# A change to a kernel

A Trainium2 kernel in Tile for eight cores. Each change is traced through the code before it is run; then its result is given, and at the end why.

## The inputs

From the reference program:

~~~python
D_MODEL = 1024
BATCH = 1
SEQ = 2048
DEPTH = 1
HEAD_DIM = 64
A_Q_HEADS = 8
A_KV_HEADS = 2
A_GROUP = A_Q_HEADS // A_KV_HEADS
B_HEADS = 4
B_V_DIM = 2 * HEAD_DIM
A_Q = A_Q_HEADS * HEAD_DIM
A_KV = A_KV_HEADS * HEAD_DIM
B_QK = B_HEADS * 2 * HEAD_DIM
B_V = B_HEADS * B_V_DIM
MIX_WIDTH = A_Q + B_V
IN_WIDTH = A_Q + 2 * A_KV + 2 * B_QK + B_V
D_FF = 4 * D_MODEL
GRID_W = 64
ROPE_THETA = 10000.0
REL_BUCKETS = 32
REL_MAX_DIST = 128
Q_BLOCK = 128
EPS = 1e-6
kernel_name = "hymba_style_gqa_diffattn_encoder_layer"
_drawn_inputs = setup_float32
def setup_float32(seed: int = 0) -> dict:
    key = jax.random.key(0)
    ks = jax.random.split(key, 20)
    f32 = jnp.float32
    nrm = lambda k, shape, s: jax.random.normal(k, shape, f32) * s
    return {
        "x": nrm(ks[0], (BATCH, SEQ, D_MODEL), 1.0),
        "attn_norm_g": 1.0 + nrm(ks[1], (DEPTH, D_MODEL), 0.05),
        "w_in": nrm(ks[2], (DEPTH, D_MODEL, IN_WIDTH), D_MODEL ** -0.5),
        "a_q_norm_g": 1.0 + nrm(ks[3], (DEPTH, HEAD_DIM), 0.05),
        "a_k_norm_g": 1.0 + nrm(ks[4], (DEPTH, HEAD_DIM), 0.05),
        "b_q_norm_g": 1.0 + nrm(ks[5], (DEPTH, HEAD_DIM), 0.05),
        "b_k_norm_g": 1.0 + nrm(ks[6], (DEPTH, HEAD_DIM), 0.05),
        "lambda_q1": nrm(ks[7], (DEPTH, HEAD_DIM), 0.1),
        "lambda_k1": nrm(ks[8], (DEPTH, HEAD_DIM), 0.1),
        "lambda_q2": nrm(ks[9], (DEPTH, HEAD_DIM), 0.1),
        "lambda_k2": nrm(ks[10], (DEPTH, HEAD_DIM), 0.1),
        "b_subln_g": 1.0 + nrm(ks[11], (DEPTH, B_V_DIM), 0.05),
        "rel_bias": nrm(ks[12], (REL_BUCKETS, B_HEADS), 0.5),
        "w_out": nrm(ks[13], (DEPTH, MIX_WIDTH, D_MODEL), MIX_WIDTH ** -0.5),
        "mlp_norm_g": 1.0 + nrm(ks[14], (DEPTH, D_MODEL), 0.05),
        "w_up": nrm(ks[15], (DEPTH, D_MODEL, D_FF), D_MODEL ** -0.5),
        "w_down": nrm(ks[16], (DEPTH, D_FF, D_MODEL), D_FF ** -0.5),
    }
def setup_float32(seed=0):
    import zlib
    import numpy as np
    out = dict(_drawn_inputs(seed))
    spreads = {}
    factors = {'a_q_norm_g': 8.0,
     'a_k_norm_g': 8.0,
     'lambda_k1': 23.44,
     'lambda_q2': 31.866,
     'lambda_k2': 53.156,
     'lambda_q1': 8.0}
    for name, (base, spread) in spreads.items():
        noise = np.random.default_rng([zlib.crc32(name.encode()), seed]).standard_normal(out[name].shape)
        drawn = base * np.exp(spread * noise) if base else spread * noise
        out[name] = __import__('jax').numpy.asarray(drawn.astype(out[name].dtype))
    for name, factor in factors.items():
        out[name] = (out[name] * factor).astype(out[name].dtype)
    return out
def setup_inputs():
    return {k: jnp.asarray(v).astype(jnp.bfloat16) for k, v in setup_float32(0).items()}
~~~

## The kernel

This version passes the check below. Parts that the changes do not touch are left out, as marked.

~~~python
import math
from contextlib import ExitStack
import numpy as np
import ml_dtypes
import concourse.bass as bass
from concourse import mybir
F32 = mybir.dt.float32
BF = mybir.dt.bfloat16
FH = mybir.dt.float16
ACT = mybir.ActivationFunctionType
ALU = mybir.AluOpType
AX = mybir.AxisListType
EPS = 1e-6
LAMBDA_INIT = 0.8 - 0.6 * math.exp(0.0)
GROUPS = [list(range(8))]
def input_shard_spec():
    return {"x": (None, ("core_a", "core_b", "hbm"), None)}
def _rope_tables():
    half = 32
    inv = (1.0 / (np.float32(10000.0) ** (np.arange(0, half, 2, dtype=np.float32) / np.float32(half)))).astype(np.float32)
    pos = np.arange(2048)
    ar = (pos // 64).astype(np.float32)[:, None] * inv[None, :]
    ac = (pos % 64).astype(np.float32)[:, None] * inv[None, :]
    cr, sr, cc, sc = np.cos(ar), np.sin(ar), np.cos(ac), np.sin(ac)
    c = np.concatenate([cr, cr, cc, cc], axis=1)
    s = np.concatenate([-sr, sr, -sc, sc], axis=1)
    return np.concatenate([c, s], axis=1).astype(np.float32)
def _bucket(rel):
    n = np.abs(rel)
    edges = np.array([12, 16, 23, 32, 46, 64, 91])
    large = 8 + (n[..., None] >= edges).sum(-1)
    return (rel > 0) * 16 + np.where(n < 8, n, np.minimum(large, 15))
def _bias_tables():
    t = np.zeros((8, 32, 1032), np.float32)
    for r in range(8):
        left, right = (r + 7) % 8, (r + 1) % 8
        x = np.concatenate([
            1793 + np.arange(512),
            1793 - (left - r) * 256 + np.arange(256),
            2049 - (right - r) * 256 + np.arange(256),
            2048 - 256 * (np.arange(8) - r),
        ])
        b = _bucket(2048 - x)
        t[r, b, np.arange(1032)] = 1.0
    return t.reshape(256, 1032).astype(ml_dtypes.bfloat16)
def _consts():
    c = np.zeros((128, 256), np.float32)
    c[:, 0:128] = np.eye(128)
    c[:, 128:256] = np.eye(128)[::-1]
    return c.astype(ml_dtypes.bfloat16)
# ... lines 51 to 57 stand in the diff
    rope_d = nc.inline_tensor(_rope_tables(), name="rope_tab")
    oneh_d = nc.inline_tensor(_bias_tables(), name="bias_onehot")
    cons_d = nc.inline_tensor(_consts(), name="const_mats")
    w_d = nc.dram_tensor("bias_line", [4, 1024], BF)
    es = ExitStack()
    P0 = es.enter_context(tc.sbuf_pool(name="P0", bufs=1))
    Ws = ExitStack()
    W = Ws.enter_context(tc.sbuf_pool(name="W", bufs=1, side="right"))
    KVs = ExitStack()
    KV = KVs.enter_context(tc.sbuf_pool(name="KV", bufs=1))
    INs = ExitStack()
    IN = INs.enter_context(tc.sbuf_pool(name="IN", bufs=1, side="right"))
    TM = INs.enter_context(tc.sbuf_pool(name="TM", bufs=1, side="right"))
    PS = es.enter_context(tc.psum_pool(name="PS", bufs=3))
    def b2(name, dt=F32):
        return PS.tile([128, 2, 512] if dt == F32 else [128, 2, 1024], dt, name=name, tag="b2")
    def po(name, dt=F32):
# ... lines 75 to 81 stand in the diff
    cons = P0.tile([128, 256], BF, name="cons")
    gT = IN.tile([16, 128], BF, name="gT")
    w_kva = IN.tile([128, 8, 256], BF, name="w_kva")
    w_qa = IN.tile([128, 8, 512], BF, name="w_qa")
    w_kb = IN.tile([128, 8, 512], BF, name="w_kb")
    w_vb = IN.tile([128, 8, 512], BF, name="w_vb")
    w_qb = IN.tile([128, 8, 512], BF, name="w_qb")
    rope = IN.tile([128, 2, 128], F32, name="rope")
    oneh = IN.tile([32, 1032], BF, name="oneh")
    gb = KV.tile([128, 2, 64], BF, name="gb")
    g2 = KV.tile([128, 2], BF, name="g2")
    lamv = KV.tile([128, 4, 64], BF, name="lamv")
    subg = KV.tile([128, 128], BF, name="subg")
# ... lines 95 to 125 stand in the diff
    nc.vector.tensor_copy(out=identh[:], in_=ident)
    onesc = P0.tile([128, 1], BF, name="onesc")
    nc.vector.memset(onesc[:], 1.0)
    recvA = KV.tile([128, 8, 516], FH, name="recvA")
    recvB = KV.tile([128, 8, 2056], BF, name="recvB")
    sendA = IN.tile([128, 516], FH, name="sendA")
    sendB = IN.tile([128, 2056], BF, name="sendB")
    vA_s = sendA[:, 256:516].bitcast(BF).rearrange("p (t k e) -> p t k e", t=2, k=2)
# ... lines 134 to 139 stand in the diff
        h = pool.tile([128, n], F32, name="rsq_h", tag=tag + "h")
        nc.vector.tensor_scalar(out=h[:], in0=a[:], scalar1=-0.5, scalar2=None, op0=ALU.mult)
        y = pool.tile([128, n], F32, name="rsq_y", tag=tag + "y")
        nc.vector.tensor_scalar(
            out=y[:].bitcast(I32), in0=a[:].bitcast(I32), scalar1=-0.5, scalar2=1597463007.0, op0=ALU.mult, op1=ALU.add
        )
        t = pool.tile([128, n], F32, name="rsq_t", tag=tag + "t")
        for _ in range(2):
            nc.vector.tensor_tensor(out=t[:], in0=y[:], in1=y[:], op=ALU.mult)
            nc.vector.tensor_tensor(out=t[:], in0=t[:], in1=h[:], op=ALU.mult)
            nc.vector.scalar_tensor_tensor(out=y[:], in0=t[:], scalar=1.5, in1=y[:], op0=ALU.add, op1=ALU.mult)
        return y
    gcol = P0.tile([128, 16], F32, name="gcol")
    pg = po("pg", BF)
# ... lines 154 to 166 stand in the diff
                ps[:, c // 4, (c % 4) * 128:(c % 4 + 1) * 128], lhsT=x_sb[:, tb, c * 128:(c + 1) * 128], rhs=dg[:],
# ... lines 168 to 173 stand in the diff
                in1=gcol[:, q * 4:q * 4 + 4].unsqueeze(2).to_broadcast([128, 4, 128]),
                op=ALU.mult,
# ... lines 176 to 196 stand in the diff
            for c in range(8):
                nc.tensor.matmul(
# ... lines 199 to 223 stand in the diff
            )
            xw = xn[:, tb].rearrange("p n (a b c) -> p n a b c", a=2, b=2)
            tv = t2[:, tb].rearrange("p n (a b c) -> p n a b c", a=2, b=2)
            sv = tab[:, tb, 1, :].rearrange("p (a b c) -> p a b c", a=2, b=2)
            for b in range(2):
                nc.vector.tensor_tensor(
                    out=tv[:, :, :, b, :],
                    in0=xw[:, :, :, 1 - b, :],
# ... lines 232 to 249 stand in the diff
        tb, ch = u // 4, u % 4
        if ch == 0:
            mps[j, tb] = PA.tile([128, 2, 4], F32, name="mp", tag="mp")
        mp = mps[j, tb]
        ps = b2("ps_mx")
        for kk in range(2):
            nc.tensor.matmul(
                ps[:, kk, :],
                lhsT=qpair[kk * 64:(kk + 1) * 64, j, tb * 128:(tb + 1) * 128],
                rhs=recvA[kk * 64:(kk + 1) * 64, ch * 2:ch * 2 + 2, 0:256],
                start=True,
                stop=True,
            )
        nc.vector.tensor_reduce(out=mp[:, :, ch], in_=ps[:], axis=AX.X, op=ALU.max)
        if ch == 3:
            nc.vector.tensor_reduce(out=mpad[:, tb, 64:66], in_=mp[:], axis=AX.X, op=ALU.max)
    def a_aug(j):
        ps = b2("ps_mt")
        for tb in range(2):
            nc.tensor.matmul(
                ps[0:66, 0, tb * 128:(tb + 1) * 128], lhsT=mpad[:, tb, :], rhs=ident, start=True, stop=True
            )
        nc.vector.tensor_scalar(
            out=qaug[64:66, :, :].rearrange("p (k j) q -> p k j q", k=2)[:, :, j, :],
# ... lines 274 to 284 stand in the diff
            nc.tensor.transpose(tp[:, 0, tb * 128:(tb + 1) * 128], kr[:, tb].rearrange("p n d -> p (n d)"), identh[:])
# ... lines 286 to 357 stand in the diff
        nc.tensor.matmul(ps[0:4, i, :], lhsT=rb[:], rhs=oneh[:, i * 512:(i + 1) * 512], start=True, stop=True)
    nc.scalar.copy(out=wl[:], in_=ps[0:4].rearrange("p a b -> p (a b)"))
    nc.sync.dma_start(out=w_d[:, :], in_=wl[:])
    hk = IN.tile([128, 4, 640], BF, name="hk")
    def hankel(start, n):
        v = w_d[:, bass.ds(start, n)]
        return bass.AP(v.tensor, v.offset, [[1, 128], [1024, 4], [1, n]])
    nc.sync.dma_start(out=hk[:, :, 0:384], in_=hankel(0, 384))
    nc.sync.dma_start(out=hk[:, :, 384:512], in_=hankel(512, 128))
# ... lines 367 to 380 stand in the diff
        nc.vector.tensor_scalar(out=ncf[:, h, 0:1], in0=rb0[:, h:h + 1], scalar1=-1.0, scalar2=None, op0=ALU.mult)
        nc.vector.tensor_scalar(
            out=ncf[:, h, 1:3], in0=ps[:, 0, 127:129], scalar1=-1.0, scalar2=None, op0=ALU.mult
        )
        nc.scalar.activation(out=ebias[:, h, 0:256], in_=ps[:, 1, 128:384], func=ACT.Exp, bias=ncf[:, h, 0:1])
# ... lines 386 to 391 stand in the diff
    def load_up(pool, i, gate=True):
        t = pool.tile([128, 8, 1024], BF, name="w_up_sb%d" % i)
        if gate:
            nc.gpsimd.tensor_copy(out=t[0:1, 0, 0:1], in_=recvB[0:1, 0, 0:1])
        nc.sync.dma_start(out=t[:], in_=w_up[:, :, i * 1024:(i + 1) * 1024])
        w_up_sb[i] = t
    w_out_sb = W.tile([128, 8, 1024], BF, name="w_out_sb")
    nc.gpsimd.tensor_copy(out=w_out_sb[0:1, 0, 0:1], in_=recvB[0:1, 0, 0:1])
    nc.sync.dma_start(out=w_out_sb[:], in_=ins["w_out"][0].rearrange("(c p) n -> p c n", p=128))
    Us = ExitStack()
    U = Us.enter_context(tc.sbuf_pool(name="U", bufs=1, side="right", reuse_waits="tile"))
    load_up(U, 0)
    load_up(U, 1)
    ATs = ExitStack()
    PB = ATs.enter_context(tc.sbuf_pool(name="PB", bufs=2, side="right", reuse_waits="tile"))
    AT = ATs.enter_context(tc.sbuf_pool(name="AT", bufs=1, side="right", reuse_waits="tile"))
    mixed = P0.tile([128, 2, 1024], BF, name="mixed")
    mixA = mixed[:, :, 0:512].rearrange("p t (k j e) -> p t k j e", k=2, j=4)
    pid_v = nc.vector.partition_id()
# ... lines 411 to 418 stand in the diff
            ptB[h] = PB.tile([128, 8, 2, 2, 256], BF, name="ptB", tag="ptB")
        pt = ptB[h]
        st = b2("stB")
        for kt in range(2):
            for c in range(2):
                nc.tensor.matmul(
                    st[:, c, kt * 256:(kt + 1) * 256],
                    lhsT=recvB[c * 64:(c + 1) * 64, s, h * 256 + kt * 128:h * 256 + kt * 128 + 128],
                    rhs=qbT[c * 64:(c + 1) * 64, h, :],
                    start=True,
                    stop=True,
                )
        nc.scalar.activation(
            out=pt[:, s, :, :, :].rearrange("p c k q -> p (c k q)"),
            in_=st[:].rearrange("p c q -> p (c q)"),
            func=ACT.Exp,
            bias=cfar[:, h, s:s + 1],
        )
    def b_fix(h):
        pt = ptB[h]
        def fix(sl, kt0, kt1, q0, q1, e0, e1):
            a = pt[:, bass.ds(sl, 1), :, kt0:kt1, q0:q1].rearrange("p s c k q -> p (s c) (k q)")
            e = ebias[:, h, e0:e1].unsqueeze(1).to_broadcast([128, 2, e1 - e0])
            nc.vector.tensor_tensor(out=a, in0=a, in1=e, op=ALU.mult)
        fix(s_mid, 0, 2, 0, 256, 0, 512)
# ... lines 444 to 451 stand in the diff
        started.add(key)
    def b_pv(h, s, o):
        pt = ptB[h]
        for kt in range(2):
            vofs = 1024 + kt * 516 + h * 129
            for i in range(4):
                bank, ofs = (0, i * 129) if i < 3 else (1, 0)
                acc(
                    o, bank, o[:, bank, ofs:ofs + 129], pt[:, s, i // 2, kt, (i % 2) * 128:(i % 2 + 1) * 128],
                    recvB[:, s, vofs:vofs + 129], s == 7 and kt == 1,
                )
    osBs = {}
    def b_evac(h, o):
        os_ = PA.tile([128, 4, 129], F32, name="osB", tag="osB", bufs=1)
        nc.vector.tensor_copy(out=os_[:, 0:3, :], in_=o[:, 0, 0:387].rearrange("p (i e) -> p i e", i=3))
        nc.vector.tensor_copy(out=os_[:, 3, :], in_=o[:, 1, 0:129])
        osBs[h] = os_
    def b_post(h):
        os_ = osBs[h]
        r = PA.tile([128, 4], F32, name="rB", tag="rB")
        nc.vector.reciprocal(out=r[:], in_=os_[:, :, 128])
        nc.vector.tensor_scalar(out=r[:, 2:4], in0=r[:, 2:4], scalar1=neglam[:], scalar2=None, op0=ALU.mult)
        ob = PA.tile([128, 2, 128], F32, name="obB", tag="obB", bufs=1)
        for qb in range(2):
            t = PA.tile([128, 128], F32, name="tB", tag="tB")
            nc.vector.tensor_scalar(out=t[:], in0=os_[:, qb, 0:128], scalar1=r[:, qb:qb + 1], scalar2=None, op0=ALU.mult)
            nc.vector.scalar_tensor_tensor(
                out=ob[:, qb, :], in0=os_[:, 2 + qb, 0:128], scalar=r[:, 2 + qb:3 + qb], in1=t[:], op0=ALU.mult, op1=ALU.add
            )
        yc = PA.tile([128, 2, 128], F32, name="ycB", tag="ycB", bufs=1)
        nc.vector.tensor_scalar(out=yc[:], in0=ob[:], scalar1=-(2.0 ** 72), scalar2=2.0 ** 72, op0=ALU.max, op1=ALU.min)
        sq = PA.tile([128, 2, 128], F32, name="sqB", tag="sqB", bufs=1)
        nc.vector.scalar_tensor_tensor(out=sq[:], in0=yc[:], scalar=2.0 ** -64, in1=yc[:], op0=ALU.mult, op1=ALU.mult)
        ss = PA.tile([128, 2], F32, name="ssB", tag="ssB")
        nc.vector.tensor_reduce(out=ss[:], in_=sq[:], axis=AX.X, op=ALU.add)
        fin = PA.tile([128, 2], F32, name="finB", tag="finB")
        nc.vector.tensor_scalar(
            out=fin[:], in0=ss[:], scalar1=2.0 ** 64, scalar2=1.0 - LAMBDA_INIT, op0=ALU.is_lt, op1=ALU.mult
        )
        ms = PA.tile([128, 2], F32, name="msB", tag="msB")
# ... lines 492 to 498 stand in the diff
                out=mixed[:, qb, 512 + h * 128:512 + (h + 1) * 128], in0=ob[:, qb, :], scalar=rr[:, qb:qb + 1],
                in1=subg[:], op0=ALU.mult, op1=ALU.mult,
            )
    ptA = {}
    def a_scores(j, u):
        kv, sp = u // 4, u % 4
        h = kv * 4 + j
        st = b2("stA")
        for i in range(4):
            nc.tensor.matmul(
                st[:, i // 2, (i % 2) * 256:(i % 2 + 1) * 256],
                lhsT=kaug[0:66, kv, sp * 2 + i // 2, (i % 2) * 128:(i % 2 + 1) * 128],
                rhs=qaug[0:66, h, :],
                start=True,
                stop=True,
            )
        pt = PA.tile([128, 4, 256], BF, name="ptA", tag="ptA", bufs=3)
        nc.scalar.activation(
            out=pt[:].rearrange("p k q -> p (k q)"), in_=st[:].rearrange("p k q -> p (k q)"), func=ACT.Exp
        )
        ptA[j, u] = pt
    def a_pv(j, u, o):
        kv, sp = u // 4, u % 4
        pt = ptA[j, u]
        for i in range(4):
            vofs = 256 + (i % 2) * 130 + kv * 65
            for qb in range(2):
                ofs = 129 + (kv * 2 + qb) * 65
                acc(
                    o, 1, o[:, 1, ofs:ofs + 65], pt[:, i, qb * 128:(qb + 1) * 128],
                    recvA[:, sp * 2 + i // 2, vofs:vofs + 65].bitcast(BF), sp == 3 and i == 3,
                )
    def a_evac(j, o):
        ov = o[:, 1, 129:389].rearrange("p (k t e) -> p t k e", k=2, t=2)
        r = PA.tile([128, 2, 2], F32, name="rA", tag="rA")
        nc.vector.reciprocal(out=r[:], in_=ov[:, :, :, 64])
        nc.vector.tensor_tensor(
            out=mixA[:, :, :, j, :], in0=ov[:, :, :, 0:64], in1=r[:].unsqueeze(3).to_broadcast([128, 2, 2, 64]), op=ALU.mult
        )
    with tc.manual_schedule(engines={PE}):
        o = None
        for st_ in range(6):
            for u in range(8):
                if st_ + 1 < 4:
                    a_max(st_ + 1, u)
                if 1 <= st_ <= 4:
                    b_scores(st_ - 1, u)
                if st_ < 4:
                    a_scores(st_, u)
# ... lines 548 to 553 stand in the diff
                    if 0 <= sl - 2 < 4:
                        b_pv(sl - 2, ul, o)
                if u == 0 and st_ > 0:
                    if st_ - 1 < 4:
                        a_evac(st_ - 1, o)
                    if st_ >= 3:
                        b_evac(st_ - 3, o)
                        b_post(st_ - 3)
            if 1 <= st_ <= 4:
                b_fix(st_ - 1)
            if st_ + 1 < 4:
                a_aug(st_ + 1)
        b_pv(3, 7, o)
        b_evac(3, o)
        b_post(3)
    ATs.close()
    KVs.close()
    ML = es.enter_context(tc.sbuf_pool(name="ML", bufs=1, reuse_waits="tile"))
    MT = es.enter_context(tc.sbuf_pool(name="MT", bufs=2, reuse_waits="tile"))
    mixT = P0.tile([128, 8, 256], BF, name="mixT")
    hT = ML.tile([128, 8, 256], BF, name="hT")
    sqT = ML.tile([128, 8, 256], BF, name="sqT")
    x1b = ML.tile([128, 8, 256], BF, name="x1b")
    x1 = ML.tile([128, 2, 1024], F32, name="x1")
# ... lines 578 to 583 stand in the diff
                acc(t, (d % 4) // 2, ap[:, tb * 128:(tb + 1) * 128], x_sb[:, tb, d * 128:(d + 1) * 128], ident, False)
        else:
            acc(t, (d % 4) // 2, ap, w_out_sb[:, c, d * 128:(d + 1) * 128], mixT[:, c, :], c == 7)
    def mix_t(c0, n):
        tp = b2("tp_mix", BF)
        for c in range(c0, c0 + n):
            for tb in range(2):
                nc.tensor.transpose(
                    tp[:, 0, (c - c0) * 256 + tb * 128:(c - c0) * 256 + (tb + 1) * 128],
                    mixed[:, tb, c * 128:(c + 1) * 128], ident,
                )
        nc.scalar.copy(out=mixT[:, c0:c0 + n, :].rearrange("p c t -> p (c t)"), in_=tp[:, 0, 0:n * 256])
    with tc.manual_schedule(engines={PE}):
        mix_t(0, 4)
        for d in range(8):
            xacc(d, -1)
        for c in range(4):
            for d in range(8):
                xacc(d, c)
        mix_t(4, 3)
        for c in range(4, 7):
            for d in range(8):
                xacc(d, c)
        mix_t(7, 1)
        for d in range(8):
            xacc(d, 7)
    for d in range(8):
        ap = xps[d // 4][:, (d % 4) // 2, (d % 2) * 256:(d % 2 + 1) * 256]
        if d % 2:
            nc.scalar.activation(out=hT[:, d, :], in_=ap, func=ACT.Copy, scale=gcol[:, 8 + d:9 + d])
        else:
            nc.vector.tensor_scalar(out=hT[:, d, :], in0=ap, scalar1=gcol[:, 8 + d:9 + d], scalar2=None, op0=ALU.mult)
    for i in range(2):
        v = xps[i][:].rearrange("p a b -> p (a b)")
        nc.vector.tensor_copy(out=x1b[:, i * 4:i * 4 + 4, :].rearrange("p c t -> p (c t)"), in_=v)
        nc.scalar.activation(
            out=sqT[:, i * 4:i * 4 + 4, :].rearrange("p c t -> p (c t)"), in_=v, func=ACT.Square, scale=1.0 / 32
# ... lines 621 to 624 left out
    for i in range(4):
        t = ML.tile([128, 8, 1024], BF, name="w_dn%d" % i)
        nc.sync.dma_start(
            out=t[:], in_=ins["w_down"][0].rearrange("(c p) n -> p c n", p=128)[:, i * 8:(i + 1) * 8, :]
        )
        w_dn.append(t)
    uT = ML.tile([128, 32, 256], BF, name="uT")
    def up(f4):
        ps = b2("ps_u")
# ... lines 634 to 645 left out
        nc.vector.tensor_tensor(
            out=uT[:, f4 * 4:f4 * 4 + 4, :].rearrange("p f t -> p (f t)"), in0=ur[:], in1=ur[:], op=ALU.mult
        )
    r2 = P0.tile([128, 2], F32, name="r2")
    with tc.manual_schedule(engines={PE}):
        up(0)
        up(1)
        ps = po("ps_ss")
        for tb in range(2):
# ... lines 655 to 659 left out
        nc.vector.tensor_scalar(out=r2[:], in0=ps[:, 0, 0:2], scalar1=EPS, scalar2=None, op0=ALU.add)
        nc.vector.reciprocal(out=r2[:], in_=r2[:])
        for tb in range(2):
            tp = po("tp_x1", BF)
            for c in range(8):
                nc.tensor.transpose(tp[:, 0, c * 128:(c + 1) * 128], x1b[:, c, tb * 128:(tb + 1) * 128], ident)
            nc.vector.tensor_copy(out=x1[:, tb, :], in_=tp[:, 0, :])
# ... lines 667 to 670 left out
    Us.close()
    YP = es.enter_context(tc.sbuf_pool(name="YP", bufs=1, side="right", reuse_waits="tile"))
    pieces = [(0, 0, 512), (0, 512, 512), (1, 0, 512), (1, 512, 256), (1, 768, 256)]
    yall = [YP.tile([128, 8, n], BF, name="yall%d" % i) for i, (_, _, n) in enumerate(pieces)]
    with tc.collective(replica_groups=GROUPS, shared_outs=[y[:] for y in yall], sems=len(pieces)) as cc:
        for i, (tb, d0, n) in enumerate(pieces):
# ... lines 677 to 682 left out
            nc.vector.scalar_tensor_tensor(
                out=ysb[:, tb, d0:d0 + n], in0=ps[:, 0, 0:n], scalar=r2[:, tb:tb + 1], in1=x1[:, tb, d0:d0 + n],
                op0=ALU.mult, op1=ALU.add,
# ... lines 686 to 693 left out
    es.close()
    Ws.close()
~~~

## The check

Each version is built for the chip and then run in the instruction-level simulator with its race detector on. The run must end, and the outputs must be finite and agree with the reference within bounds. A version can fail by a data race, a semaphore race, a deadlock, NaN or inf, wrong values, a read of memory that it has not written, or a refusal by the build. The simulator fills memory that was never written with NaN and refuses most reads of bytes that still belong to an earlier tile. Tile gives a tile its slot at its first write; tiles of one tag take their slots in the order in which the code first writes them, while other ready work may be reordered; a deadlock over slots is found when the kernel is built.

## Change 1, to the kernel above

~~~diff
--- before.py
+++ after.py
@@ -51,7 +51,8 @@
 def kernel(tc, ins, outs):
     nc = tc.nc
     out = outs[0]
-    PE = mybir.EngineType.PE
+    E_ = mybir.EngineType
+    PE = E_.PE
     I32 = mybir.dt.int32
     nc.allow_low_precision(reason="16-bit operands with fp32 accumulation").__enter__()
     nc.allow_non_contiguous_dma(reason="small vectors and column blocks").__enter__()
@@ -75,7 +76,6 @@
         return PS.tile([128, 2, 512] if dt == F32 else [128, 2, 1024], dt, name=name, tag="o", bufs=1)
     warm = P0.tile([128, 1], F32, name="warm")
     nc.vector.memset(warm[:], 0.0)
-    nc.scalar.activation(out=warm[:], in_=warm[:], func=ACT.Exp)
     x_sb = P0.tile([128, 2, 1024], BF, name="x_sb")
     xv = ins["x"][0].rearrange("(t p) d -> p t d", p=128)
     w_in = ins["w_in"][0].rearrange("(c p) n -> p c n", p=128)
@@ -95,31 +95,33 @@
     rb = KV.tile([32, 4], BF, name="rb")
     rb0 = KV.tile([128, 4], BF, name="rb0")
     pid_g = nc.gpsimd.partition_id()
-    with tc.manual_schedule(engines={mybir.EngineType.SP, mybir.EngineType.Activation, mybir.EngineType.Pool}):
-        nc.sync.dma_start(out=x_sb[:, 0, :], in_=xv[:, 0, :])
-        nc.scalar.dma_start(out=x_sb[:, 1, :], in_=xv[:, 1, :])
-        nc.sync.dma_start(out=cons[:], in_=cons_d[:, :])
-        nc.sync.dma_start(out=w_kva[:], in_=w_in[:, :, 512:768])
-        nc.scalar.dma_start(out=gT[0:8, :], in_=ins["attn_norm_g"][0].rearrange("(c p) -> c p", p=128))
-        nc.scalar.dma_start(out=gT[8:16, :], in_=ins["mlp_norm_g"][0].rearrange("(c p) -> c p", p=128))
-        nc.gpsimd.dma_start(
-            out=rope[:], in_=rope_d[bass.ds(pid_g * 256, 256), :].rearrange("(t p) c -> p t c", p=128)
-        )
-        for i, k in enumerate(["a_q_norm_g", "a_k_norm_g"]):
-            nc.gpsimd.dma_start(out=gb[:, i, :], in_=ins[k][0].partition_broadcast(128))
-        nc.sync.dma_start(out=w_qa[:], in_=w_in[:, :, 0:512])
-        nc.sync.dma_start(out=w_kb[:], in_=w_in[:, :, 1280:1792])
-        nc.sync.dma_start(out=w_vb[:], in_=w_in[:, :, 1792:2304])
-        nc.sync.dma_start(out=w_qb[:], in_=w_in[:, :, 768:1280])
-        for i, k in enumerate(["b_q_norm_g", "b_k_norm_g"]):
-            for c in range(2):
-                nc.gpsimd.dma_start(out=g2[c * 64:(c + 1) * 64, i:i + 1], in_=ins[k][0].rearrange("(p o) -> p o", o=1))
-        nc.gpsimd.dma_start(out=oneh[:], in_=oneh_d[bass.ds(pid_g * 32, 32), :])
-        nc.gpsimd.dma_start(out=rb[:], in_=ins["rel_bias"][:, :])
-        nc.gpsimd.dma_start(out=rb0[:], in_=ins["rel_bias"][0].partition_broadcast(128))
-        for i, k in enumerate(["lambda_q1", "lambda_q2", "lambda_k1", "lambda_k2"]):
-            nc.gpsimd.dma_start(out=lamv[:, i, :], in_=ins[k][0].partition_broadcast(128))
-        nc.gpsimd.dma_start(out=subg[:], in_=ins["b_subln_g"][0].partition_broadcast(128))
+    pro = ExitStack()
+    pro.enter_context(tc.manual_schedule(engines={E_.SP, E_.Activation, E_.Pool, E_.DVE, E_.PE}))
+    nc.sync.dma_start(out=x_sb[:, 0, :], in_=xv[:, 0, :])
+    nc.scalar.dma_start(out=x_sb[:, 1, :], in_=xv[:, 1, :])
+    nc.scalar.activation(out=warm[:], in_=warm[:], func=ACT.Exp)
+    nc.sync.dma_start(out=gT[0:8, :], in_=ins["attn_norm_g"][0].rearrange("(c p) -> c p", p=128))
+    nc.sync.dma_start(out=gT[8:16, :], in_=ins["mlp_norm_g"][0].rearrange("(c p) -> c p", p=128))
+    nc.sync.dma_start(out=w_kva[:], in_=w_in[:, :, 512:768])
+    nc.gpsimd.dma_start(out=cons[:], in_=cons_d[:, :])
+    nc.gpsimd.dma_start(
+        out=rope[:], in_=rope_d[bass.ds(pid_g * 256, 256), :].rearrange("(t p) c -> p t c", p=128)
+    )
+    for i, k in enumerate(["a_q_norm_g", "a_k_norm_g"]):
+        nc.gpsimd.dma_start(out=gb[:, i, :], in_=ins[k][0].partition_broadcast(128))
+    nc.sync.dma_start(out=w_qa[:], in_=w_in[:, :, 0:512])
+    nc.sync.dma_start(out=w_kb[:], in_=w_in[:, :, 1280:1792])
+    nc.sync.dma_start(out=w_vb[:], in_=w_in[:, :, 1792:2304])
+    nc.sync.dma_start(out=w_qb[:], in_=w_in[:, :, 768:1280])
+    nc.gpsimd.dma_start(out=oneh[:], in_=oneh_d[bass.ds(pid_g * 32, 32), :])
+    nc.gpsimd.dma_start(out=rb[:], in_=ins["rel_bias"][:, :])
+    nc.gpsimd.dma_start(out=rb0[:], in_=ins["rel_bias"][0].partition_broadcast(128))
+    for i, k in enumerate(["b_q_norm_g", "b_k_norm_g"]):
+        for c in range(2):
+            nc.sync.dma_start(out=g2[c * 64:(c + 1) * 64, i:i + 1], in_=ins[k][0].rearrange("(p o) -> p o", o=1))
+    for i, k in enumerate(["lambda_q1", "lambda_q2", "lambda_k1", "lambda_k2"]):
+        nc.sync.dma_start(out=lamv[:, i, :], in_=ins[k][0].partition_broadcast(128))
+    nc.sync.dma_start(out=subg[:], in_=ins["b_subln_g"][0].partition_broadcast(128))
     ident = cons[:, 0:128]
     anti = cons[:, 128:256]
     identh = P0.tile([128, 128], FH, name="identh")
@@ -134,6 +136,22 @@
     vB_s = sendB[:, 1024:2056].rearrange("p (t h e) -> p t h e", t=2, h=4)
     nc.vector.memset(vA_s[:, :, :, 64:65], 1.0)
     nc.vector.memset(vB_s[:, :, :, 128:129], 1.0)
+    qaug = KV.tile([128, 8, 256], FH, name="qaug")
+    qpair = KV.tile([128, 4, 256], FH, name="qpair")
+    qbT = KV.tile([128, 4, 256], BF, name="qbT")
+    kaug = KV.tile([128, 2, 8, 256], FH, name="kaug")
+    nc.gpsimd.memset(kaug[64:66, 0], 0.0)
+    nc.gpsimd.memset(kaug[64:65, 0], 64.0)
+    nc.gpsimd.memset(kaug[64:66, 1], 64.0)
+    nc.gpsimd.memset(kaug[64:65, 1], 0.0)
+    mpad = KV.tile([128, 2, 66], BF, name="mpad")
+    nc.gpsimd.memset(mpad[:], 0.0)
+    mhalf = KV.tile([128, 4], F32, name="mhalf")
+    nc.gpsimd.memset(mhalf[:], -0.5)
+    def rsqrt_pool(ms, n, pool, tag):
+        a = pool.tile([128, n], F32, name="rsp_a", tag=tag + "a")
+        nc.gpsimd.tensor_scalar(out=a[:], in0=ms, scalar1=EPS, scalar2=-0.5, op0=ALU.add, op1=ALU.pow)
+        return a
     def rsqrt_dve(ms, n, pool, tag, eps=EPS):
         a = pool.tile([128, n], F32, name="rsq_a", tag=tag + "a")
         nc.vector.tensor_scalar(out=a[:], in0=ms, scalar1=eps, scalar2=None, op0=ALU.add)
@@ -154,13 +172,17 @@
     nc.tensor.transpose(pg[:, 0, 0:16], gT[:], ident[0:16, 0:16])
     nc.vector.tensor_copy(out=gcol[:], in_=pg[:, 0, 0:16])
     xT = IN.tile([128, 8, 256], FH, name="xT")
+    ssx = TM.tile([128, 2], F32, name="x_ss")
+    rx = []
     for tb in range(2):
-        junk = TM.tile([128, 1024], BF, name="x_sq%d" % tb)
-        ss = TM.tile([128, 1], F32, name="x_ss%d" % tb)
-        nc.scalar.activation(out=junk[:], in_=x_sb[:, tb, :], func=ACT.Square, scale=1.0 / 32, accum_out=ss[:])
-        r = rsqrt_dve(ss[:], 1, TM, "x%d" % tb)
+        junk = TM.tile([128, 1024], BF, name="x_sq%d" % tb, tag="x_sq")
+        nc.scalar.activation(
+            out=junk[:], in_=x_sb[:, tb, :], func=ACT.Square, scale=1.0 / 32, accum_out=ssx[:, tb:tb + 1]
+        )
+        rx.append(rsqrt_pool(ssx[:, tb:tb + 1], 1, TM, "x%d" % tb))
+    for tb in range(2):
         dg = TM.tile([128, 128], FH, name="dg%d" % tb)
-        nc.vector.tensor_scalar(out=dg[:], in0=ident, scalar1=r[:], scalar2=None, op0=ALU.mult)
+        nc.vector.tensor_scalar(out=dg[:], in0=ident, scalar1=rx[tb][:], scalar2=None, op0=ALU.mult)
         ps = b2("ps_x%d" % tb)
         for c in range(8):
             nc.tensor.matmul(
@@ -168,6 +190,13 @@
                 start=True, stop=True,
             )
         for q in range(2):
+            if tb == 1 and q == 1:
+                for c in range(4, 8):
+                    nc.scalar.activation(
+                        out=xT[:, c, 128:256], in_=ps[:, 1, (c - 4) * 128:(c - 3) * 128], func=ACT.Copy,
+                        scale=gcol[:, c:c + 1],
+                    )
+                continue
             nc.vector.tensor_tensor(
                 out=xT[:, q * 4:q * 4 + 4, tb * 128:(tb + 1) * 128],
                 in0=ps[:, q, :].rearrange("p (c t) -> p c t", c=4),
@@ -176,21 +205,19 @@
             )
     ropeq = IN.tile([128, 2, 2, 64], FH, name="ropeq")
     ropek = IN.tile([128, 2, 2, 64], FH, name="ropek")
-    for tab, gi, scl in ((ropek, 1, 1.0), (ropeq, 0, 0.125)):
+    def fold_rope(tab, gi, scl):
         g = gb[:, gi, :]
         gs = IN.tile([128, 2, 64], F32, name="gs%d" % gi)
-        nc.gpsimd.tensor_scalar(out=gs[:, 0, :], in0=g, scalar1=scl, scalar2=None, op0=ALU.mult)
+        nc.vector.tensor_scalar(out=gs[:, 0, :], in0=g, scalar1=scl, scalar2=None, op0=ALU.mult)
         gv = g.rearrange("p (a b c) -> p a b c", a=2, b=2)
         gw = gs[:, 1, :].rearrange("p (a b c) -> p a b c", a=2, b=2)
-        nc.gpsimd.tensor_scalar(out=gw[:, :, 0, :], in0=gv[:, :, 1, :], scalar1=scl, scalar2=None, op0=ALU.mult)
-        nc.gpsimd.tensor_scalar(out=gw[:, :, 1, :], in0=gv[:, :, 0, :], scalar1=scl, scalar2=None, op0=ALU.mult)
-        nc.gpsimd.tensor_tensor(
+        nc.vector.tensor_scalar(out=gw[:, :, 0, :], in0=gv[:, :, 1, :], scalar1=scl, scalar2=None, op0=ALU.mult)
+        nc.vector.tensor_scalar(out=gw[:, :, 1, :], in0=gv[:, :, 0, :], scalar1=scl, scalar2=None, op0=ALU.mult)
+        nc.vector.tensor_tensor(
             out=tab[:], in0=rope[:].rearrange("p t (a d) -> p t a d", a=2),
             in1=gs[:].unsqueeze(1).to_broadcast([128, 2, 2, 64]), op=ALU.mult
         )
-    gqk = KV.tile([128, 1], F32, name="gqk")
-    nc.vector.tensor_tensor(out=gqk[:], in0=g2[:, 0:1], in1=g2[:, 1:2], op=ALU.mult)
-    nc.vector.tensor_scalar(out=gqk[:], in0=gqk[:], scalar1=0.125, scalar2=None, op0=ALU.mult)
+    fold_rope(ropek, 1, 1.0)
     def proj(w, n, name):
         ps = b2(name)
         for tb in range(2):
@@ -199,25 +226,32 @@
                     ps[:, tb, 0:n], lhsT=xT[:, c, tb * 128:(tb + 1) * 128], rhs=w[:, c, 0:n], start=(c == 0), stop=(c == 7)
                 )
         return ps
-    def headnorm(src, n, name, dt):
+    def hn_sq(src, n, name):
         sq = TM.tile([128, 2, n, 64], F32, name=name + "_sq", tag="sq%d" % n)
         nc.scalar.activation(out=sq[:], in_=src, func=ACT.Square, scale=0.125)
+        return sq
+    def hn_r(sq, n, name, pool=False):
         ms = TM.tile([128, 2 * n], F32, name=name + "_ms", tag="ms%d" % n)
         nc.vector.tensor_reduce(
             out=ms[:], in_=sq[:].rearrange("p t h d -> p (t h) d"), axis=AX.X, op=ALU.add
         )
-        r = rsqrt_dve(ms[:], 2 * n, TM, "hn%d" % n)
+        if pool:
+            return rsqrt_pool(ms[:], 2 * n, TM, "hp%d" % n)
+        return rsqrt_dve(ms[:], 2 * n, TM, "hn%d" % n)
+    def hn_xn(src, r, n, name, dt):
         xn = TM.tile([128, 2, n, 64], dt, name=name + "_xn", tag="xn%d%s" % (n, dt))
         rv = r[:].rearrange("p (t h) -> p t h", t=2)
-        for tb in range(2):
-            nc.vector.tensor_tensor(
-                out=xn[:, tb], in0=src[:, tb], in1=rv[:, tb].unsqueeze(2).to_broadcast([128, n, 64]), op=ALU.mult
-            )
+        nc.vector.tensor_tensor(
+            out=xn[:], in0=src, in1=rv.unsqueeze(3).to_broadcast([128, 2, n, 64]), op=ALU.mult
+        )
         return xn
     def do_rope(xn, tab, n, name):
         t1 = TM.tile([128, 2, n, 64], FH, name=name + "_t1", tag="t1%d" % n)
         t2 = TM.tile([128, 2, n, 64], FH, name=name + "_t2", tag="t2%d" % n)
-        ob = TM.tile([128, 2, n, 64], FH, name=name + "_ro", tag="ro%d" % n)
+        if n == 8:
+            ob = TM.tile([128, 4, 2, 2, 64], FH, name=name + "_ro", tag="ro%d" % n)
+        else:
+            ob = TM.tile([128, 2, n, 64], FH, name=name + "_ro", tag="ro%d" % n)
         for tb in range(2):
             nc.vector.tensor_tensor(
                 out=t1[:, tb], in0=xn[:, tb], in1=tab[:, tb, 0, :].unsqueeze(1).to_broadcast([128, n, 64]), op=ALU.mult
@@ -232,18 +266,16 @@
                     in1=sv[:, :, b, :].unsqueeze(1).to_broadcast([128, n, 2, 16]),
                     op=ALU.mult,
                 )
-        nc.vector.tensor_tensor(out=ob[:], in0=t1[:], in1=t2[:], op=ALU.add)
+        if n == 8:
+            for tb in range(2):
+                nc.vector.tensor_tensor(
+                    out=ob[:].rearrange("p j t k d -> p t k j d")[:, tb],
+                    in0=t1[:, tb].rearrange("p (k j) d -> p k j d", k=2),
+                    in1=t2[:, tb].rearrange("p (k j) d -> p k j d", k=2), op=ALU.add
+                )
+        else:
+            nc.vector.tensor_tensor(out=ob[:], in0=t1[:], in1=t2[:], op=ALU.add)
         return ob
-    qaug = KV.tile([128, 8, 256], FH, name="qaug")
-    qpair = KV.tile([128, 4, 256], FH, name="qpair")
-    qbT = KV.tile([128, 4, 256], BF, name="qbT")
-    kaug = KV.tile([128, 2, 8, 256], FH, name="kaug")
-    nc.gpsimd.memset(kaug[64:66, 0], 0.0)
-    nc.gpsimd.memset(kaug[64:65, 0], 64.0)
-    nc.gpsimd.memset(kaug[64:66, 1], 64.0)
-    nc.gpsimd.memset(kaug[64:65, 1], 0.0)
-    mpad = KV.tile([128, 2, 66], BF, name="mpad")
-    nc.gpsimd.memset(mpad[:], 0.0)
     PA = KVs.enter_context(tc.sbuf_pool(name="PA", bufs=2))
     mps = {}
     def a_max(j, u):
@@ -274,11 +306,23 @@
             in0=ps[64:66, 0, 0:256].unsqueeze(1).to_broadcast([2, 2, 256]),
             scalar1=-1.0 / 64, scalar2=None, op0=ALU.mult,
         )
+    def hv(ps, n):
+        return ps[:, :, 0:n * 64].rearrange("p t (h d) -> p t h d", h=n)
+    def transpose8(tp, bank, src, idt):
+        for tb in range(2):
+            xf = src[:, tb].rearrange("p n d -> p (n d)")
+            for h in range(4):
+                nc.tensor.transpose(
+                    tp[:, bank, h * 256 + tb * 128:h * 256 + (tb + 1) * 128], xf[:, h * 128:(h + 1) * 128], idt
+                )
     with tc.collective(replica_groups=GROUPS, shared_outs=[recvA[:], recvB[:]], sems=2) as cc:
         semA, semB = cc.sems
-        ps = proj(w_kva, 256, "p_kva")
-        xn = headnorm(ps[:, :, 0:128].rearrange("p t (h d) -> p t h d", h=2), 2, "ka", FH)
-        nc.scalar.copy(out=vA_s[:, :, :, 0:64], in_=ps[:, :, 128:256].rearrange("p t (k e) -> p t k e", k=2))
+        pka = proj(w_kva, 256, "p_kva")
+        sq = hn_sq(hv(pka, 2), 2, "ka")
+        r = hn_r(sq, 2, "ka", True)
+        nc.scalar.copy(out=vA_s[:, :, :, 0:64], in_=pka[:, :, 128:256].rearrange("p t (k e) -> p t k e", k=2))
+        pqa = proj(w_qa, 512, "p_qa")
+        xn = hn_xn(hv(pka, 2), r, 2, "ka", FH)
         kr = do_rope(xn, ropek, 2, "ka")
         tp = po("tp_ka", FH)
         for tb in range(2):
@@ -286,72 +330,60 @@
         nc.vector.tensor_copy(out=sendA[:, 0:256], in_=tp[:, 0, 0:256])
         cc.remote_dma_broadcast_einops(recvA[:], sendA[:], remote_sem=semA, repeat="R p f -> S p R f")
         cc.wait_inc(semA, 16, acquire=[recvA[:]])
-        kb_s = sendB[:, 0:1024].rearrange("p (h t) -> p h t", h=4)
-        ps = proj(w_kb, 512, "p_kb")
-        xn = headnorm(ps[:].rearrange("p t (h d) -> p t h d", h=8), 8, "kb", BF)
+        fold_rope(ropeq, 0, 0.125)
+        sq = hn_sq(hv(pqa, 8), 8, "qa")
+        r = hn_r(sq, 8, "qa")
+        pkb = proj(w_kb, 512, "p_kb")
+        xn = hn_xn(hv(pqa, 8), r, 8, "qa", FH)
+        qr = do_rope(xn, ropeq, 8, "qa")
+        sq = hn_sq(hv(pkb, 8), 8, "kb")
+        r = hn_r(sq, 8, "kb")
+        xk = hn_xn(hv(pkb, 8), r, 8, "kb", BF)
+        tp = po("tp_qp", FH)
+        for j in range(4):
+            for tb in range(2):
+                nc.tensor.transpose(
+                    tp[:, 0, j * 256 + tb * 128:j * 256 + (tb + 1) * 128],
+                    qr[:, j, tb].rearrange("p k d -> p (k d)"), identh[:],
+                )
+        nc.scalar.copy(out=qpair[:].rearrange("p j t -> p (j t)"), in_=tp[:, 0, :])
+        pvb = proj(w_vb, 512, "p_vb")
         tp = po("tp_kb", BF)
-        for tb in range(2):
-            xf = xn[:, tb].rearrange("p n d -> p (n d)")
-            for h in range(4):
-                nc.tensor.transpose(
-                    tp[:, 0, h * 256 + tb * 128:h * 256 + (tb + 1) * 128], xf[:, h * 128:(h + 1) * 128], ident
-                )
+        transpose8(tp, 0, xk, ident)
         nc.scalar.copy(out=sendB[:, 0:1024], in_=tp[:, 0, :])
-        ps = proj(w_vb, 512, "p_vb")
-        for tb in range(2):
-            nc.scalar.copy(out=vB_s[:, tb, :, 0:128], in_=ps[:, tb].rearrange("p (h e) -> p h e", h=4))
+        for tb in range(2):
+            nc.scalar.copy(out=vB_s[:, tb, :, 0:128], in_=pvb[:, tb].rearrange("p (h e) -> p h e", h=4))
         cc.remote_dma_broadcast_einops(recvB[:], sendB[:], remote_sem=semB, repeat="R p f -> S p R f")
         cc.wait_inc(semB, 16, acquire=[recvB[:]])
-    ps = proj(w_qa, 512, "p_qa")
-    xn = headnorm(ps[:].rearrange("p t (h d) -> p t h d", h=8), 8, "qa", FH)
-    qr = do_rope(xn, ropeq, 8, "qa")
-    qp = TM.tile([128, 4, 2, 2, 64], FH, name="qp")
-    nc.gpsimd.tensor_copy(
-        out=qp[:].rearrange("p j t k d -> p t k j d"), in_=qr[:].rearrange("p t (k j) d -> p t k j d", k=2)
-    )
-    tp = po("tp_qp", FH)
-    for j in range(4):
-        for tb in range(2):
-            nc.tensor.transpose(
-                tp[:, 0, j * 256 + tb * 128:j * 256 + (tb + 1) * 128],
-                qp[:, j, tb].rearrange("p k d -> p (k d)"), identh[:],
-            )
-    nc.scalar.copy(out=qpair[:].rearrange("p j t -> p (j t)"), in_=tp[:, 0, :])
     tq = po("tp_qa", FH)
     for h in range(8):
         for tb in range(2):
             nc.tensor.transpose(
-                tq[0:64, h // 4, (h % 4) * 256 + tb * 128:(h % 4) * 256 + (tb + 1) * 128], qr[:, tb, h, :], identh[:]
+                tq[0:64, h // 4, (h % 4) * 256 + tb * 128:(h % 4) * 256 + (tb + 1) * 128],
+                qr[:, h % 4, tb, h // 4, :], identh[:],
             )
     nc.scalar.copy(out=qaug[0:64, :, :].rearrange("p h t -> p (h t)"), in_=tq[0:64].rearrange("p a b -> p (a b)"))
+    nc.sync.dma_start(out=kaug[0:64, 1], in_=recvA[64:128, :, 0:256])
+    a_max(0, 0)
+    a_max(0, 1)
     nc.vector.tensor_copy(out=kaug[0:64, 0], in_=recvA[0:64, :, 0:256])
-    nc.scalar.dma_start(out=kaug[0:64, 1], in_=recvA[64:128, :, 0:256])
-    for u in range(4):
-        a_max(0, u)
-    ps = proj(w_qb, 512, "p_qb")
-    xn = headnorm(ps[:].rearrange("p t (h d) -> p t h d", h=8), 8, "qb", BF)
+    pqb = proj(w_qb, 512, "p_qb")
+    sq = hn_sq(hv(pqb, 8), 8, "qb")
+    r = hn_r(sq, 8, "qb")
+    a_max(0, 2)
+    a_max(0, 3)
+    xq = hn_xn(hv(pqb, 8), r, 8, "qb", BF)
+    gqk = KV.tile([128, 1], F32, name="gqk")
+    nc.gpsimd.tensor_tensor(out=gqk[:], in0=g2[:, 0:1], in1=g2[:, 1:2], op=ALU.mult)
+    nc.gpsimd.tensor_scalar(out=gqk[:], in0=gqk[:], scalar1=0.125, scalar2=None, op0=ALU.mult)
     tp = po("tp_qb", BF)
-    for tb in range(2):
-        xf = xn[:, tb].rearrange("p n d -> p (n d)")
-        for h in range(4):
-            nc.tensor.transpose(
-                tp[:, 0, h * 256 + tb * 128:h * 256 + (tb + 1) * 128], xf[:, h * 128:(h + 1) * 128], ident
-            )
+    transpose8(tp, 0, xq, ident)
     nc.scalar.activation(
         out=qbT[:].rearrange("p h t -> p (h t)"), in_=tp[:, 0, :], func=ACT.Copy, scale=gqk[:]
     )
     for u in range(4, 8):
         a_max(0, u)
     a_aug(0)
-    lp = KV.tile([128, 2, 64], F32, name="lp")
-    nc.vector.tensor_tensor(out=lp[:], in0=lamv[:, 0:2, :], in1=lamv[:, 2:4, :], op=ALU.mult)
-    ls = KV.tile([128, 2], F32, name="ls")
-    nc.vector.tensor_reduce(out=ls[:], in_=lp[:], axis=AX.X, op=ALU.add)
-    le = KV.tile([128, 2], F32, name="le")
-    nc.scalar.activation(out=le[:], in_=ls[:], func=ACT.Exp)
-    neglam = KV.tile([128, 1], F32, name="neglam")
-    nc.vector.tensor_tensor(out=neglam[:], in0=le[:, 1:2], in1=le[:, 0:1], op=ALU.subtract)
-    nc.vector.tensor_scalar(out=neglam[:], in0=neglam[:], scalar1=-LAMBDA_INIT, scalar2=None, op0=ALU.add)
     wl = IN.tile([4, 1024], BF, name="wl")
     ps = b2("p_w")
     for i in range(2):
@@ -367,14 +399,24 @@
     nc.sync.dma_start(out=hk[:, :, 512:640], in_=hankel(768, 128))
     cfar = KV.tile([128, 4, 8], F32, name="cfar")
     rbb = IN.tile([32, 4, 128], BF, name="rbb")
-    nc.vector.tensor_copy(out=rbb[:], in_=rb[:].unsqueeze(2).to_broadcast([32, 4, 128]))
+    nc.gpsimd.tensor_copy(out=rbb[:], in_=rb[:].unsqueeze(2).to_broadcast([32, 4, 128]))
     ps = b2("p_cf")
     for h in range(4):
         nc.tensor.matmul(ps[:, 0, h * 8:h * 8 + 8], lhsT=rbb[:, h, :], rhs=oneh[:, 1024:1032], start=True, stop=True)
     nc.vector.tensor_copy(out=cfar[:].rearrange("p h r -> p (h r)"), in_=ps[:, 0, 0:32])
+    pro.close()
+    lp = KV.tile([128, 2, 64], F32, name="lp")
+    nc.gpsimd.tensor_tensor(out=lp[:], in0=lamv[:, 0:2, :], in1=lamv[:, 2:4, :], op=ALU.mult)
+    ls = KV.tile([128, 2], F32, name="ls")
+    nc.vector.tensor_reduce(out=ls[:], in_=lp[:], axis=AX.X, op=ALU.add)
+    le = KV.tile([128, 2], F32, name="le")
+    nc.scalar.activation(out=le[:], in_=ls[:], func=ACT.Exp)
+    neglam = KV.tile([128, 1], F32, name="neglam")
+    nc.gpsimd.tensor_tensor(out=neglam[:], in0=le[:, 1:2], in1=le[:, 0:1], op=ALU.subtract)
+    nc.gpsimd.tensor_scalar(out=neglam[:], in0=neglam[:], scalar1=-LAMBDA_INIT, scalar2=None, op0=ALU.add)
     ebias = KV.tile([128, 4, 768], BF, name="ebias")
     ncf = KV.tile([128, 4, 3], F32, name="ncf")
-    for h in range(4):
+    def near_bias(h):
         ps = b2("p_e%d" % h)
         nc.tensor.matmul(ps[:, 0, 0:256], lhsT=anti, rhs=hk[:, h, 384:640], start=True, stop=True)
         nc.tensor.matmul(ps[:, 1, 0:384], lhsT=anti, rhs=hk[:, h, 0:384], start=True, stop=True)
@@ -386,6 +428,9 @@
         nc.scalar.activation(out=ebias[:, h, 256:512], in_=ps[:, 1, 0:256], func=ACT.Exp, bias=ncf[:, h, 0:1])
         nc.scalar.activation(out=ebias[:, h, 512:640], in_=ps[:, 0, 0:128], func=ACT.Exp, bias=ncf[:, h, 1:2])
         nc.scalar.activation(out=ebias[:, h, 640:768], in_=ps[:, 0, 128:256], func=ACT.Exp, bias=ncf[:, h, 2:3])
+    with tc.manual_schedule(engines={PE}):
+        for h in range(4):
+            near_bias(h)
     INs.close()
     w_up_sb = {}
     w_up = ins["w_up"][0].rearrange("(c p) n -> p c n", p=128)
@@ -411,8 +456,6 @@
     s_mid = nc.vector.snap(pid_v)
     s_left = nc.vector.snap((pid_v + 7) % 8)
     s_right = nc.vector.snap((pid_v + 1) % 8)
-    mhalf = AT.tile([128, 2], F32, name="mhalf")
-    nc.gpsimd.memset(mhalf[:], -0.5)
     ptB = {}
     def b_scores(h, s):
         if s == 0:
@@ -444,8 +487,9 @@
         fix(s_left, 1, 2, 0, 128, 512, 640)
         fix(s_right, 0, 1, 128, 256, 640, 768)
     started = set()
+    uid = [0]
     def acc(o, bank, ap, lhsT, rhs, last):
-        key = (o.name if hasattr(o, "name") else id(o), id(o), bank)
+        key = (uid[0], bank)
         nc.tensor.matmul(
             ap, lhsT=lhsT, rhs=rhs, start=key not in started, stop=last, skip_group_check=True
         )
@@ -492,7 +536,7 @@
         nc.vector.tensor_scalar(out=ms[:], in0=ss[:], scalar1=2.0 ** 64, scalar2=2.0 ** 57, op0=ALU.min, op1=ALU.mult)
         nc.vector.tensor_scalar(out=ms[:], in0=ms[:], scalar1=EPS, scalar2=None, op0=ALU.add)
         rr = PA.tile([128, 2], F32, name="rrB", tag="rrB")
-        nc.gpsimd.tensor_tensor(out=rr[:], in0=ms[:], in1=mhalf[:], op=ALU.pow)
+        nc.gpsimd.tensor_tensor(out=rr[:], in0=ms[:], in1=mhalf[:, 0:2], op=ALU.pow)
         nc.vector.tensor_tensor(out=rr[:], in0=rr[:], in1=fin[:], op=ALU.mult)
         for qb in range(2):
             nc.vector.scalar_tensor_tensor(
@@ -548,6 +592,7 @@
                 sl, ul = (st_, u - 1) if u > 0 else (st_ - 1, 7)
                 if ul == 0:
                     o = po("acc")
+                    uid[0] += 1
                 if sl >= 0:
                     if sl < 4:
                         a_pv(sl, ul, o)
@@ -578,6 +623,7 @@
     xps = [b2("x1T%d" % i) for i in range(2)]
     def xacc(d, c):
         t = xps[d // 4]
+        uid[0] = 100 + d // 4
         ap = t[:, (d % 4) // 2, (d % 2) * 256:(d % 2 + 1) * 256]
         if c < 0:
             for tb in range(2):
~~~

### Trace

1. Hunks in order.
- `E_` and `PE = E_.PE`: renaming only.
- The `warm` Exp moves into the new `pro` region.
- `pro` is a manual schedule over SP, Activation, Pool, DVE and PE. Loads are reordered: `cons` goes to gpsimd; `gT`, `g2`, `lamv`, `subg` go to sync.
- `qaug`, `qpair`, `qbT`, `kaug`, `mpad` are declared earlier; `mhalf` [128,4] is now in KV; `rsqrt_pool` is new.
- x norm: `ssx` with two columns, `x_sq` as one shared tag, and the last quarter of `xT` on ScalarE.
- `fold_rope` runs on vector; `headnorm` splits into `hn_sq`, `hn_r`, `hn_xn`; `ob` for n=8 becomes [128,4,2,2,64].
- The collective body is interleaved with the q projection; the second `kaug` half loads through sync; `gqk`, `rbb`, `lp`, `neglam` move to gpsimd.
- `pro.close()` follows `cfar`; `near_bias` runs under a PE manual schedule.
- `acc` keys on `uid[0]`; `mhalf[:, 0:2]` is used in `b_post`.

2. Do the moved loads write the bytes that are read? `g2`, `lamv`, `subg` and `gT` are all bfloat16 tiles filled from bfloat16 inputs, so sync needs no cast; the Trainium skill ties casting DMAs to gpsimd only. `cons` is bfloat16 from a bfloat16 table. Each of the four `g2` pieces is [64,1], and together they cover both columns and both halves. `warm` is zeroed by the vector memset before the Exp. All loaded names have a writer before their first reader.

3. Five fixed in-order engines: can a cycle form? Data edges in the printed body run forward in program order. Over the slots of one tag, a cycle needs an old tile that is still accessed at or after the new tile's first write, so each tag is counted.
- `b2`, three slots: `ps_x0`=0, `ps_x1`=1, `p_kva`=2, `p_qa`=0, `p_kb`=1, `p_vb`=2.
- `p_qa` takes `ps_x0`'s slot, whose reads ended with `xT`. `hn_xn(hv(pka, 2)...)` comes after `p_qa` but before `p_kb`, so `p_kva` has no late reader when `p_vb` needs its slot.
- `p_kb` is last read by the `xk` line, before `p_vb`.
- Next: `a_max(0,0)`=0, `a_max(0,1)`=1, `p_qb`=2, `a_max(0,2)`=0, `a_max(0,3)`=1, then `xq` reads `p_qb`. The next `b2` tile, that of `a_max(0,4)`, is first written only after that read.
- The remaining tiles up to `pro.close()`, those of `a_max(0,4)` to `a_max(0,7)`, `ps_mt`, `p_w` and `p_cf`, are each drained beside their writers. No `b2` cycle.

4. Tag "o", one slot: `pg`, `tp_ka`, `tp_qp`, `tp_kb`, `tp_qa`, `tp_qb`. The `qpair` copy drains `tp_qp` before `tp_kb` opens; `sendB[:, 0:1024]` drains `tp_kb`; the `qaug` copy drains `tp_qa`; the `qbT` activation drains `tp_qb`. One live tile at every moment.

5. TM tags, one buffer. The suspicious case is `hn8y`, returned as `r` and read later.
- `r` for qa is read by `hn_xn(hv(pqa, 8)...)`, which precedes `r = hn_r(sq, 8, "kb")`.
- `r` for kb is read by `xk` before qb writes it; `r` for qb is read by `xq`.
- `sq8` is consumed by the reduce in the matching `hn_r` before the next `hn_sq`.
- `xn8` differs by dtype: qa uses the FH tag; kb and qb share the BF tag, and `transpose8(tp, 0, xk, ident)` comes before `xq`.
- `ro8` is written once and `qr` remains live through `tp_qa`.
- `x_sq` is written twice by ScalarE and never read. `rx` uses tags `x0a` and `x1a`, so both survive.
The slot question closes on `xk` preceding the qb norm.

6. Can the collective stall the fixed queues? Send A needs `sendA`, made by `tp_ka` from kva work only; nothing before it reads `recvA`. Send B needs `tp_kb` and `pvb`, neither of which reads `recvA`. If the wait for A sits on Pool ahead of send B, every core still issues A without needing B. The sync queue's `kaug` load waits for `recvA`, but the weights, `g2`, `lamv` and `subg` were issued earlier on that queue; `wl` and `hk` follow and feed only later work. Gpsimd's `gqk` and `rbb` sit after the wait for B and are needed by no send. The engine carrying the remote send and its ready signals is not printed; on the printed order no cycle appears. The two semaphores remain separate, each waited once at 16, so the interleaving gives neither wait a second source.

7. Layout of the new `ob`. It is [p, j, t, k, d]; the add writes `"p j t k d -> p t k j d"` at `[:, tb]`, giving [p,k,j,d], with inputs `(k j)` split by k=2, so head h lands at j=h%4, k=h//4. First trip h=0: `qr[:, 0, tb, 0, :]`. Middle h=5: `qr[:, 1, tb, 1, :]`. Last h=7: `qr[:, 3, tb, 1, :]`. `qr[:, j, tb]` flattened by `(k d)` is the 128 columns the removed `qp` held. For n=2, `kr[:, tb]` keeps the old [128,2,n,64] form.

8. `hn_xn` merges two calls: `in0` is a [128,2,n,64] PSUM view with t stepping 512 floats, `in1` is `rv.unsqueeze(3)` broadcast to the same shape. One PSUM input, three free dims, sizes equal.
For n=2 it selects columns 0:128 of both banks, the k part.
Broadcast and source agree.

9. xT split. For tb=1, q=1 ScalarE reads bank 1, c=4 at columns 0:128 through c=7 at 384:512, scaled by `gcol[:, c:c+1]`, writing `xT[:, c, 128:256]`. Vector's q=0 reads bank 0. All eight c are covered for both tb, and the banks differ. The language's bank tracking would order them anyway.

10. Operand legality on gpsimd. `rsqrt_pool` reads `ssx` or `ms`, both SBUF float32. The Trainium skill says GpSimd cannot access PSUM; `gqk`, `rbb`, `lp` and `neglam` also read SBUF only. `op1=ALU.pow` with -0.5 gives (ms+EPS)^-0.5, the value the iteration approximated, on a positive base. Whether the immediate form of pow is accepted on Pool is not stated by the skill; the earlier gpsimd `tensor_tensor` pow shows the operation exists, not this form. A small residue stays here.

11. `kaug`: memsets touch partitions 64:66, the DMA writes 0:64 of index 1, the vector copy 0:64 of index 0; disjoint. `mpad` is zeroed before `a_max(0,3)` writes columns 64:66 for tb 0. `mhalf` sits in KV, which closes after the last `b_post(3)`. Lifetimes hold.

12. `uid` keys. Six `po("acc")` tiles get uid 1 to 6. At st_=1, u=0 the pair is (0,7): old `o`, uid still 1, then `a_evac`. At u=1, ul=0 opens uid 2. The final `b_pv(3,7,o)` uses uid 6. In `xacc`, d=0 and d=3 give keys (100,0) and (100,1); d=4 and d=7 give (101,0) and (101,1). Each bank gets one start, and the second column half finds its bits cleared and overwrites, which the Trainium skill names as a valid idiom. Were a left-out line after this to call `acc`, uid would be stale at 101; those lines are not printed.

13. Near bias and space. `near_bias` uses one `b2` tile per head, with hk, anti and ncf as before; forcing PE order adds no backward edge. Space falls: `qp` and one 2 KiB `x_sq` are gone, against 16 bytes of `mhalf` and small pool scratch.

14. Weighing. No printed fault survives. The riskiest new access is the late `hn_xn` read of a projection PSUM tile under fixed order on five engines; it closes because `xn = hn_xn(hv(pka, 2), r, 2, "ka", FH)` stands before `pkb` and, two tiles on, `pvb` reuses the slot. Residual doubt lies with a collective inside a manual schedule (D) and immediate pow on Pool (H). The forecast is a pass.

Verdict before the run: it passes the check (chance of passing: 82 in 100).

### Result

The version was refused by the build.

~~~text
AssertionError: tensor_scalar on nc.gpsimd: op0=add and op1=pow must each be one of bypass, add, subtract, mult, max, min, is_equal, is_gt, is_ge, is_le, is_lt, the Pool engine's TENSOR_SCALAR op set (neuron-cc: NCC_IXCG966 "Instruction engine check failed (Pool)"; a bit-vector op pair is a Vector-engine-only form there, NCC_IBIR766). not_equal and the bit-vector ops run on nc.vector.tensor_scalar; divide, pow, mod and abs_max on neither engine's tensor_scalar
~~~

## Trying a fix

The message refuses a gpsimd tensor_scalar with op0=add and op1=pow, because the Pool engine's TENSOR_SCALAR set has no pow. The only printed line with that pair is in rsqrt_pool, new in change 1; its first call is in the x norm. Step 10 left this form open. The message says that pow is in neither engine's tensor_scalar, so a move to nc.vector would not help. A repair can supply (ms + EPS)^-0.5 on Pool in accepted forms: an add alone, then the tensor_tensor pow that b_post already uses. Its exponent exists: mhalf, [128,4] of -0.5, is filled before the first call, and the calls need n = 1, 1 and 4. The other printed gpsimd tensor_scalar calls use only mult or add.

~~~diff
--- before.py
+++ after.py
@@ -151,5 +151,6 @@
     def rsqrt_pool(ms, n, pool, tag):
         a = pool.tile([128, n], F32, name="rsp_a", tag=tag + "a")
-        nc.gpsimd.tensor_scalar(out=a[:], in0=ms, scalar1=EPS, scalar2=-0.5, op0=ALU.add, op1=ALU.pow)
+        nc.gpsimd.tensor_scalar(out=a[:], in0=ms, scalar1=EPS, scalar2=None, op0=ALU.add)
+        nc.gpsimd.tensor_tensor(out=a[:], in0=a[:], in1=mhalf[:, 0:n], op=ALU.pow)
         return a
     def rsqrt_dve(ms, n, pool, tag, eps=EPS):
~~~

The add is in the printed set, and the tensor_tensor pow is the form that the passing kernel builds. Width 4 of mhalf covers the largest n. The second instruction reads and writes the same element of a, on the same partitions, and adds no tile and no backward edge to the Pool order. What remains is a fault that the early refusal hid, such as the collective inside the five-engine manual schedule or a slot deadlock; the counts in the trace speak against one. Chance of passing: 86 in 100.

The patched version passed the check.

The run confirms that the build accepts the split and that the patched version passes the whole check; it was not run on a chip. The patch cures the fault for the check and keeps the reciprocal root on Pool, giving up only the fused form: each call now issues two Pool instructions. The passing kernel's `pow` wrote a separate tile `rr`; the in-place form was first tried here. No other printed line needs mending.

## Why change 1 failed

Which operations are legal depends on the engine and the instruction together, so a `tensor_tensor` pow on Pool does not license the same operation inside a `tensor_scalar`. The rule is stated by the build's message. Before the change these norms went through `rsqrt_dve`, which forms the root with `mult` and `add` and uses no power operation, and the only gpsimd `pow` printed was the `tensor_tensor` in `b_post`.

On a chip. The build refuses this version, so no program exists and nothing reaches a chip.

The trace in hindsight. Step 10 reached the line and asked the right question, "Whether the immediate form of pow is accepted on Pool", then left it as "a small residue", and the trace forecast a pass. It rightly said that the gpsimd `tensor_tensor` pow does not show this form to be legal. Step 14 then ranked a late `hn_xn` read as the riskiest new access, when this form was the fault. The passing code hinted at the split: `b_post` adds `EPS` with a `tensor_scalar`, then spends a separate `tensor_tensor` and a memset tile of -0.5 on the power. That tile would be needless if an immediate exponent were accepted. This is a hint and not proof.

Step 6 is also off. It supposed a wait for A sitting on Pool and placed `gqk` and `rbb` after one for B. By default `cc.wait_inc` executes nothing and holds no engine; later accesses to `recvA` or `recvB` wait. Its conclusion of no cycle stands, and the patched version's pass agrees with it.

To carry over. When a change adds an instruction or alters its ops or its engine, check each op against that instruction's own set on that engine.
